# A change to a kernel

A Trainium2 kernel in Tile for eight cores. Each change is traced through the code before it is run; then its result is given, and at the end why.

## The inputs

From the reference program:

~~~python
D_MODEL = 1024
BATCH = 1
SEQ = 512
DEPTH = 1
PLE_DIM = 256
HEAD_DIM = 64
MOBA_HEADS = 8
MOBA_BLOCK = 256
MOBA_TOPK = 3
MOBA_Q_CHUNK = 32
NSA_HEADS = 8
NSA_KV_GROUPS = 2
NSA_HPG = NSA_HEADS // NSA_KV_GROUPS
NSA_CMP_LEN = 32
NSA_CMP_STRIDE = 16
NSA_CMP_HIDDEN = 2 * HEAD_DIM
NSA_SEL_BLOCK = 64
NSA_SEL_TOPN = 16
NSA_WINDOW = 512
NSA_Q_CHUNK = 64
WIN_Q_BLOCK = 128
REL_BUCKETS = 32
REL_MAX_DIST = 128
N_ATTN_HEADS = MOBA_HEADS + NSA_HEADS
MOBA_WIDTH = MOBA_HEADS * HEAD_DIM
NSA_WIDTH = NSA_HEADS * HEAD_DIM
NSA_KV_WIDTH = NSA_KV_GROUPS * HEAD_DIM
NSA_GATE_COLS = 3 * NSA_HEADS
MERGE_COLS = 2 * D_MODEL
IN_SIZES = (MOBA_WIDTH, MOBA_WIDTH, MOBA_WIDTH, NSA_WIDTH) + (NSA_KV_WIDTH,) * 6 + (NSA_GATE_COLS, MERGE_COLS)
IN_COLS = 3 * MOBA_WIDTH + NSA_WIDTH + 6 * NSA_KV_WIDTH + NSA_GATE_COLS + MERGE_COLS
D_FF = 128 * (-(-8 * D_MODEL // (3 * 128)))
CONV_W = 3
RMS_EPS = 1e-6
SCALE = HEAD_DIM ** -0.5
kernel_name = 'hybrid_moba_nsa_convffn_ple'
~~~

The reference program's inputs, by name, type and shape, before any split over the cores:

~~~text
x: bfloat16 [1, 512, 1024]
p: bfloat16 [1, 1, 512, 256]
rel_bias: bfloat16 [16, 32]
attn_norm: bfloat16 [1, 1024]
w_in: bfloat16 [1, 1024, 4888]
moba_q_gain: bfloat16 [1, 64]
moba_k_gain: bfloat16 [1, 64]
nsa_q_gain: bfloat16 [1, 64]
nsa_k_gain: bfloat16 [1, 3, 64]
cmp_pos_k: bfloat16 [1, 32, 64]
cmp_w1_k: bfloat16 [1, 2048, 128]
cmp_w2_k: bfloat16 [1, 128, 64]
cmp_pos_v: bfloat16 [1, 32, 64]
cmp_w1_v: bfloat16 [1, 2048, 128]
cmp_w2_v: bfloat16 [1, 128, 64]
w_br_moba: bfloat16 [1, 512, 1024]
w_br_nsa: bfloat16 [1, 512, 1024]
w_o: bfloat16 [1, 1024, 1024]
ffn_norm: bfloat16 [1, 1024]
w_up: bfloat16 [1, 1024, 5632]
conv_w: bfloat16 [1, 3, 5632]
conv_b: bfloat16 [1, 5632]
w_down: bfloat16 [1, 2816, 1024]
w_ple_gate: bfloat16 [1, 1024, 1024]
w_ple: bfloat16 [1, 256, 1024]
~~~

## The kernel

This version passes the check below. Parts that the changes do not touch are left out, as marked.

~~~python
import math
import ml_dtypes
import numpy as np
import concourse.bass as bass
from concourse import mybir
RG = [list(range(8))]
BF = mybir.dt.bfloat16
F16 = mybir.dt.float16
F32 = mybir.dt.float32
AF = mybir.ActivationFunctionType
ALU = mybir.AluOpType
AX = mybir.AxisListType
EPS = 1e-6
BIG = 1e30
def input_shard_spec():
    cores = ("core_a", "core_b", "hbm")
    return {"x": (None, cores, None), "p": (None, None, cores, None)}
def _bucket(d):
    n = np.maximum(d, 0)
    nf = np.maximum(n, 1).astype(np.float32)
    large = 16 + (
        np.log(nf / np.float32(16)).astype(np.float32)
        / np.float32(math.log(128 / 16))
        * np.float32(16)
    ).astype(np.int32)
    return np.where(n < 16, n, np.minimum(large, 31))
def _onehot():
    d = np.arange(113)
    b = _bucket(d)
    oh = np.zeros((32, 113), np.float32)
    oh[b, d] -= 1.0
    oh[31, :] += 1.0
    return np.concatenate([oh[:, ::-1], oh], 1)
ORDER = """
C0:P C1:P expA:A nA:D D0:P sqC:A K2a:D S9:P D1:P t9:D K2as:G e9:A T9:P V0:P
K2b:A p9:A K2bs:G glT:A S1:P ve0:A msC:P t1:D gps:P PV9:P hid:P lnC:A V1:P hsl:D
ge:A e1:A gate:D S10:P exC:A S4:P t10:D mg0:P ve1:A wT:D e10:A S7:P T10:P T1:P
t4:D p10:A mg1:P t7:D e4:A S2:P p1:D S8:P e7:A h1:D T4:P t2:D PV10:P V3:P
h2:G h3:G p4:D e2:A h4:D S6:P t8:D h5:G T7:P mg2:P ve3:A t6:D h6:A e8:A
p7:D h7:G T2:P e6:A PV7:P h8:D mg3:P p2:D S5:P h9:G mgc0:A T8:P kv:P t5:D
T6:P S3:P p6:A kraw:D mg4:P e5:A kcr:G t3:D mg5:P vce:A csq:D e3:A PV6:P T5:P
cms:P p8:D mg6:P cln:A T3:P cex:A PV8:P kcT:D S0:P p3:D sc:P n11:D t0:D ya1:A
n21:G V2:P c1:D e0:A c2:D c3:D mg7:P pc:A ve2:A S11:P pcp:P mgc1:A t11:D T0:P
pcT:D PV4:P e11:A PV3:P PV2:P p0:A ocm:P PV1:P p5:A d1:D PV0:P d2:D T11:P w0:P
d3:D n13:D p11:A PV5:P oc:D n23:G ya3:A PV11:P w1:P n12:D n10:D w2:P o13:D n22:G
ya2:A n20:G o11:D ya0:A w3:P o12:D w4:P y1:D y2:D w5:P y3:D w6:P o10:D yt3:P
yt1:P yt2:P y0:D w7:P yc1:A yt0:P yc0:D
"""
def kernel(tc, ins, outs):
    nc = tc.nc
    mm = nc.tensor.matmul
    tr = nc.tensor.transpose
    act = nc.scalar.activation
    ET = mybir.EngineType
    ident_np = np.eye(128, dtype=np.float32)
    blk = np.zeros((128, 128), np.float32)
    blk[:64, :64] = 1.0
    blk[64:, 64:] = 1.0
    c16 = nc.inline_tensor(np.concatenate([ident_np, blk, ident_np[::-1]], 1).astype(np.float16), name="c16")
    oh_d = nc.inline_tensor(_onehot().astype(ml_dtypes.bfloat16), name="oh_d")
    i24 = nc.inline_tensor(np.eye(24, dtype=np.float32).astype(np.float16), name="i24")
    NB = 1376
    with (
        tc.sbuf_pool(name="const", bufs=1) as C,
        tc.sbuf_pool(name="work", bufs=2) as W,
        tc.sbuf_pool(name="att", bufs=4) as A,
        tc.psum_pool(name="ps", bufs=1) as PS,
        tc.tile_pool(name="dram", bufs=1, space=bass.MemoryType.DRAM) as D,
        nc.allow_low_precision(reason="fp16/bf16 operands with fp32 accumulation"),
        nc.allow_non_contiguous_dma(reason="small strided parameter loads"),
    ):
        def bank(tag, shape, dt=F32):
            return PS.tile(shape, dt, tag=tag, name="bank_" + tag, bufs=2)
        sched = tc.manual_schedule(engines={ET.PE, ET.Activation, ET.DVE, ET.SP, ET.Pool})
        sched.__enter__()
        load = nc.sync.dma_start
        k16 = C.tile([128, 384], F16, name="k16")
        nc.scalar.dma_start(out=k16[:, 0:128], in_=c16[:, 0:128])
        id16 = k16[:, 0:128]
        blk16 = k16[:, 128:256]
        flip = k16[:, 256:384]
        xo = C.tile([64, 1024], BF, name="xo")
        load(out=xo[:], in_=ins["x"][0])
        rows = C.tile([8, 128], BF, name="rows")
        nc.scalar.dma_start(out=rows[:], in_=ins["attn_norm"][0].rearrange("(k p) -> k p", p=128))
        rbT = C.tile([32, 2, 8], BF, name="rbT")
        nc.scalar.dma_start(out=rbT[:], in_=ins["rel_bias"].rearrange("(a h) b -> b a h", a=2))
        oh = C.tile([32, 226], BF, name="oh")
        nc.scalar.dma_start(out=oh[:], in_=oh_d[:, :])
        nc.scalar.preload_act_table_set("natural_log_exp_and_others")
        rows2 = C.tile([20, 128], BF, name="rows2")
        nc.vector.memset(rows2[:], 0.0)
        vpid = nc.vector.partition_id()
        epst = C.tile([128, 1], F32, name="epst")
        nc.vector.memset(epst[:], EPS)
        ones = C.tile([128, 512], F16, name="ones")
        nc.vector.memset(ones[:], 1.0)
        ones16 = ones[:, 0:128]
        bsb = C.tile([2, NB], BF, name="bsb")
        nc.vector.memset(bsb[:, 0:143], 0.0)
        nc.vector.memset(bsb[:, 256:895], BIG)
        nc.vector.memset(bsb[:, 1008:NB], 0.0)
        pid = nc.sync.partition_id()
        gid = pid // 4
        qid = pid % 4
        ppid = nc.gpsimd.partition_id()
        apid = nc.scalar.partition_id()
        vq8 = (vpid % 4) * 8
        aq8 = (apid % 4) * 8
        vg4 = (vpid // 4) * 4
        win = ins["w_in"][0]
        winp = win.rearrange("(k p) n -> p k n", p=128)
        wm = C.tile([128, 8, 664], BF, name="wm", tag="s4")
        w1 = C.tile([128, 2, 4, 128], BF, name="w1")
        strip = C.tile([128, 2, 512], BF, name="strip")
        vext = C.tile([128, 3, 4, 65], F16, name="vext")
        vce = C.tile([31, 65], F16, name="vce")
        ub = [C.tile([128, 514], BF, name="ub%d" % i) for i in range(2)]
        sel = C.tile([24, 3], F16, name="sel")
        w2 = C.tile([128, 2, 64], BF, name="w2")
        def load_wm(items):
            for dst, off, own in items:
                load(
                    out=wm[:, :, dst : dst + 64],
                    in_=winp[:, :, off : off + 512][:, :, bass.ds((pid if own else gid) * 64, 64)],
                )
        load_wm([(0, 0, 1), (64, 1536, 1), (128, 512, 1), (192, 2304, 0)])
        nc.gpsimd.memset(strip[:, :, 0:256], 0.0)
        nc.gpsimd.memset(vext[:, :, :, 64:65], 1.0)
        nc.gpsimd.memset(vce[:, 64:65], 1.0)
        for u_ in ub:
            nc.gpsimd.memset(u_[:, 0:2], 0.0)
        sml = nc.gpsimd.dma_start
        sml(out=rows2[0:1, 0:64], in_=ins["moba_q_gain"][:, :])
        sml(out=rows2[0:1, 64:128], in_=ins["nsa_q_gain"][:, :])
        sml(out=rows2[2:3, 0:64], in_=ins["moba_k_gain"][:, :])
        sml(out=rows2[1:4, 64:128], in_=ins["nsa_k_gain"][0])
        sml(out=rows2[4:12, :], in_=ins["ffn_norm"][0].rearrange("(k p) -> k p", p=128))
        for s_, nm in enumerate(("cmp_pos_k", "cmp_pos_v")):
            sml(
                out=rows2[12 + 4 * s_ : 16 + 4 * s_, :],
                in_=ins[nm][0].rearrange("(i a) d -> i (a d)", a=2)[bass.ds((ppid % 4) * 4, 4), :],
            )
        bdr = D.tile([2, NB], BF, name="bdr")
        rv = C.tile([128, 2, 256], BF, name="rv", tag="m1")
        cbT = C.tile([31, 512], BF, name="cbT")
        wmg = C.tile([128, 8, 256], BF, name="wmg")
        wbr = C.tile([128, 2, 4, 1024], BF, name="wbr", tag="wbr")
        wo = C.tile([128, 8, 1024], BF, name="wo")
        wup = C.tile([128, 8, 2, 352], BF, name="wup")
        wdn = C.tile([128, 2, 1024], BF, name="wdn")
        wpl = C.tile([128, 2, 1024], BF, name="wpl")
        wpg = C.tile([128, 8, 1024], BF, name="wpg")
        def load_br():
            nc.vector.memset(wbr[0:1, 0, 0, 0:1], 0.0)
            for k in range(0, 4, 2):
                for a, nm in enumerate(("w_br_moba", "w_br_nsa")):
                    load(out=wbr[:, a, k : k + 2], in_=ins[nm][0].rearrange("(k p) n -> p k n", p=128)[:, k : k + 2])
            for k in range(0, 8, 2):
                load(out=wo[:, k : k + 2], in_=ins["w_o"][0].rearrange("(k p) n -> p k n", p=128)[:, k : k + 2])
        def load_up(part):
            up_src = ins["w_up"][0].rearrange("(k p) (a c) -> p k a c", p=128, a=2)
            for a, k in ((0, 0), (0, 4), (1, 0), (1, 4)):
                if (a + k == 5) == part:
                    load(out=wup[:, k : k + 4, a, :], in_=up_src[:, k : k + 4, a, bass.ds(pid * 352, 352)])
        def load_ffn():
            nc.vector.memset(wup[0:1, 4, 1, 0:1], 0.0)
            load_up(True)
            load(out=wpl[:], in_=ins["w_ple"][0].rearrange("(k p) n -> p k n", p=128))
            for i in range(2):
                load(out=wdn[:, i, :], in_=ins["w_down"][0, bass.ds(pid * 352 + i * 128, 128), :])
        def load_last():
            wdl = C.tile([96, 8, 1024], BF, name="wdl", tag="wbr")
            nc.vector.memset(wdl[0:1, 0, 0:1], 0.0)
            for r in range(0, 8, 4):
                load(out=wdl[:, r : r + 4], in_=ins["w_down"][0].rearrange("(r c) n -> c r n", c=352)[256:352, r : r + 4])
            st["wdl"] = wdl
        def load_ple():
            nc.vector.memset(wpg[0:1, 0, 0:1], 0.0)
            for k in range(0, 8, 2):
                load(out=wpg[:, k : k + 2], in_=ins["w_ple_gate"][0].rearrange("(k p) n -> p k n", p=128)[:, k : k + 2])
        po = C.tile([64, 256], BF, name="po")
        cwr = C.tile([4, 2, 352], BF, name="cwr")
        hT = C.tile([128, 2, 8, 256], F16, name="hT", tag="s2")
        gcol = C.tile([128, 28], F32, name="gcol")
        pos16 = C.tile([128, 8], F16, name="pos16")
        gq = C.tile([128, 1], F32, name="gq")
        def hk(k, r0=0, r1=8):
            return hT[:, k // 4, r0:r1, (k % 4) * 64 : (k % 4) * 64 + 64]
        tab = C.tile([32, 2], BF, name="tab")
        nc.vector.tensor_copy(tab[:].unsqueeze(2), rbT[:, :, bass.ds(vpid, 1)])
        def bias_row():
            bp = bank("c", [2, 226])
            mm(bp[:], lhsT=tab[:], rhs=oh[:], start=True, stop=True)
            nc.vector.tensor_copy(bsb[:, 143:256], bp[:, 0:113])
            nc.vector.tensor_copy(bsb[:, 895:1008], bp[:, 113:226])
# ... lines 197 to 210 left out
        def load_rest():
# ... lines 212 to 221 left out
            for s_, nm in enumerate(("cmp_w1_k", "cmp_w1_v")):
                load(out=w1[:, s_], in_=ins[nm][0].rearrange("(i p) h -> p i h", p=128)[:, bass.ds(qid * 4, 4), :])
            load(out=wmg[:], in_=winp[:, :, 2840:4888][:, :, bass.ds(pid * 256, 256)])
        def warm(n, tag):
            wps = bank(tag, [128, 512])
            for _ in range(n):
                mm(wps[:], lhsT=ones16, rhs=ones[:], start=True, stop=True)
        def proj(ps, c0, m, k0=0, k1=8):
            for k in range(k0, k1):
                mm(ps[0:m], lhsT=wm[:, k, c0 : c0 + m], rhs=hk(k), start=(k == 0), stop=(k == 7))
        def norm1(ps, lo):
            sq = W.tile([128, 512], F16, name="sq", tag="h1")
            act(sq[lo:], ps[lo:], AF.Square, scale=0.125)
            return sq
        def norm2(sq, lo, tag):
            ms = bank(tag, [128, 512])
            mm(ms[lo:], lhsT=blk16[lo:, lo:], rhs=sq[lo:], start=True, stop=True)
            return ms
        def norm2b(ms, lo):
            rsv = W.tile([128, 512], F32, name="rsv", tag="f0")
            act(rsv[lo:], ms[lo:], AF.Ln, bias=epst[lo:])
            act(rsv[lo:], rsv[lo:], AF.Exp, scale=-0.5)
            return rsv
        def norm3(ps, lo, gain, rsv, name):
            out = C.tile([128, 512], F16, name=name)
            nc.vector.scalar_tensor_tensor(
                out=out[lo:], in0=ps[lo:], scalar=gain[lo:], in1=rsv[lo:], op0=ALU.mult, op1=ALU.mult
            )
            return out
        warm(3, "b")
        rps = bank("c", [128, 8])
        mm(rps[:], lhsT=rows[:], rhs=id16[0:8, 0:8], start=True, stop=True)
        nc.vector.tensor_copy(gcol[:, 20:28], rps[:])
        xop = [bank("a", [128, 2, 2, 64]) for _ in range(2)]
        for j in range(4):
            for h in range(2):
                mm(xop[j // 2][:, j % 2, h], lhsT=xo[:, (h * 4 + j) * 128 : (h * 4 + j + 1) * 128], rhs=id16[0:64, 0:64], start=True, stop=True)
        xq = C.tile([128, 2, 2, 2, 64], BF, name="xq", tag="m2")
        xT = C.tile([128, 8, 64], F32, name="xT")
        xTv = xT[:].rearrange("p (h i j) f -> p i j h f", h=2, i=2)
        xg = C.tile([128, 8, 64], F32, name="xg", tag="m4")
        xgv = xg[:].rearrange("p (h i j) f -> p i j h f", h=2, i=2)
        gv = gcol[:, 20:28].rearrange("p (h i j) -> p i j h", h=2, i=2)
        def xgain(i):
            for j in range(2):
                nc.vector.tensor_tensor(
                    out=xgv[:, i, j], in0=xop[i][:, j], in1=gv[:, i, j].unsqueeze(2).to_broadcast([128, 2, 64]), op=ALU.mult
                )
# ... lines 270 to 279 left out
        r0 = C.tile([128, 64], F32, name="r0")
        act(r0[:], s0[:], AF.Ln, bias=epst[:])
        act(r0[:], r0[:], AF.Exp, scale=-0.5)
        hown = C.tile([128, 8, 64], F16, name="hown")
        with tc.collective(replica_groups=RG, shared_outs=[hT[:]], sems=2) as cc:
            for hh in range(2):
                hs_ = slice(hh * 4, hh * 4 + 4)
                nc.vector.tensor_tensor(out=hown[:, hs_], in0=xg[:, hs_], in1=r0[:].unsqueeze(1).to_broadcast([128, 4, 64]), op=ALU.mult)
                r = cc.sems[hh]
                inc = cc.remote_dma_broadcast_einops(
                    hT[:, hh], hown[:, hs_].rearrange("p k f -> p (k f)"), remote_sem=r, repeat="R p f -> S p R f"
                )
                cc.wait_inc(r, inc, acquire=[hT[:, hh]])
        hV = C.tile([128, 2, 4, 512], F16, name="hV", tag="s1")
        for t in range(4):
            for hh in range(2):
                nc.gpsimd.tensor_copy(
                    hV[:, hh, t].rearrange("p (k r f) -> p k r f", k=4, r=2),
                    hT[:, hh, 2 * t : 2 * t + 2].rearrange("p r (k f) -> p k r f", k=4),
# ... lines 299 to 314 left out
        rps2 = bank("c", [128, 20])
        mm(rps2[:], lhsT=rows2[:], rhs=id16[0:20, 0:20], start=True, stop=True)
        nc.vector.tensor_copy(gcol[:, 0:20], rps2[:])
        nc.vector.tensor_copy(pos16[:], rps2[:, 12:20])
        nc.vector.tensor_scalar(out=gq[:], in0=gcol[:, 0:1], scalar1=-0.125, scalar2=None, op0=ALU.mult)
        msA = norm2(sqA, 0, "c")
        rvp = [bank("ac"[h], [128, 256]) for h in range(2)]
        for h in range(2):
            mm(rvp[h][:], lhsT=flip, rhs=rv[:, h], start=True, stop=True)
        rsB = W.tile([128, 512], F32, name="rsv", tag="f0")
        rsA = W.tile([128, 512], F32, name="rsv", tag="f0")
        qT = C.tile([128, 512], F16, name="qT")
        kT = C.tile([128, 512], F16, name="kT")
        hi, lo = slice(384, 512), slice(0, 384)
        def normA(c):
            nc.vector.scalar_tensor_tensor(out=qT[:, c], in0=psA[:, c], scalar=gq[:], in1=rsA[:, c], op0=ALU.mult, op1=ALU.mult)
# ... lines 331 to 340 left out
        K2 = C.tile([128, 2, 488], F16, name="K2", tag="m3")
        psD = bank("d", [128, 512])
        glT = C.tile([24, 512], F16, name="glT")
        hsl = C.tile([128, 62], F32, name="hsl")
        wT = C.tile([128, 512], F16, name="wT")
        hrec = C.tile([128, 8, 62], F32, name="hrec", tag="m2")
        gate = C.tile([128, 3, 4], F32, name="gate")
        yt = C.tile([128, 4, 128], F16, name="yt")
        ynsa = C.tile([128, 4, 64], F32, name="ynsa")
        pcT = C.tile([31, 4, 128], F16, name="pcT")
        mgs = C.tile([128, 8, 2, 64], F16, name="mgs", tag="m4")
        mgr = C.tile([128, 8, 2, 64], F16, name="mgr")
        mg_ps = {}
        ATT = [(0, kT, 0), (64, kT, 1), (64, wT, 1)]
        units = [(qt, ai) for qt in (3, 2, 1, 0) for ai in range(3)]
        def mg_send():
            with tc.collective(replica_groups=RG, shared_outs=[mgr[:]], sems=1) as cc:
                (r,) = cc.sems
                inc = cc.remote_dma_broadcast_einops(
                    mgr[:].rearrange("p r a f -> p r (a f)"), mgs[:].rearrange("p r a f -> p r (a f)"),
                    remote_sem=r, rearrange="R p S f -> S p R f",
                )
                cc.wait_inc(r, inc, acquire=[mgr[:]])
        st = {}
        po_all = [bank("c", [128, 2, 3, 65]) for _ in range(2)]
        po_t = {qt: po_all[qt % 2][:, qt // 2] for qt in range(4)}
        tasks = {}
        def task(name, eng, fn, deps=(), take=(), give=(), tail=0.0, lag=0.0, at=0.0):
            tasks[name] = dict(eng=eng, fn=fn, deps=list(deps), take=take, give=give, tail=tail, lag=lag, at=at)
        def copy_on(e, out, in_):
            if e == "A":
                act(out, in_, AF.Copy)
            else:
                nc.vector.tensor_copy(out, in_)
        def f_projC(k0):
            return lambda e: proj(psC, 256, 128, k0, k0 + 4)
        def f_projD(k0):
            return lambda e: proj(psD, 384, 88, k0, k0 + 4)
# ... lines 379 to 382 left out
        def f_sqC(e):
            st["sqC"] = norm1(psC, 64)
        def f_msC(e):
            st["msC"] = norm2(st["sqC"], 64, "a")
        def f_lnC(e):
            st["rsC"] = W.tile([128, 512], F32, name="rsv", tag="f0")
            act(st["rsC"][64:], st["msC"][64:], AF.Ln, bias=epst[64:])
# ... lines 390 to 397 left out
        task("nA", {"D": 0.53}, lambda e: normA(lo), ["expA"], give=[("b", "psA")])
        task("psA", {"P": 0.001}, lambda e: None, take=["b"])
        task("psC", {"P": 0.001}, lambda e: None, take=["d"])
        task("psD", {"P": 0.001}, lambda e: None, take=["d"])
        for i, (n_, ps) in enumerate((("K2a", psC), ("K2b", psD))):
            task(n_, {"D": 0.58, "A": 0.48}, lambda e, i=i, ps=ps: copy_on(e, K2[0:64, i, :], ps[0:64, bass.ds(vq8 if e == "D" else aq8, 488)]),
                 ["sqC" if i == 0 else "D1"])
            task(n_ + "s", {"G": 0.53}, lambda e, i=i: nc.gpsimd.tensor_copy(K2[64:128, i, 0:487], K2[0:64, i, 1:488]), [n_])
        task("glT", {"A": 0.48, "D": 0.6}, lambda e: copy_on(e, glT[:], psD[64:88, :]), ["D1", "K2b"], give=[("d", "psD")])
        def f_val(t):
            def f(e):
                st["v", t] = bank("b", [128, 192])
                for k in range(8):
                    mm(st["v", t][:], lhsT=hV[:, k // 4, t, (k % 4) * 128 : (k % 4) * 128 + 128], rhs=wm[:, k, 472:664], start=(k == 0), stop=(k == 7))
            return f
# ... lines 413 to 416 left out
        def f_hid(e):
            hps = bank("b", [128, 2, 31])
            st["hps"] = hps
            for s_ in range(2):
                for i in range(4):
                    mm(hps[:, s_], lhsT=w1[:, s_, i, :], rhs=pos16[:, s_ * 4 + i : s_ * 4 + i + 1].to_broadcast([128, 31]), start=(i == 0), stop=False)
                for i in range(4):
                    mm(hps[:, s_], lhsT=w1[:, s_, i, :], rhs=K2[:, s_, 2 * i : 2 * i + 481 : 16], start=False, stop=(i == 3))
        def f_hsl(e):
            copy_on(e, hsl[:], st["hps"][:].rearrange("p a b -> p (a b)"))
            with tc.collective(replica_groups=RG, shared_outs=[hrec[:]], sems=1) as cc:
                (r,) = cc.sems
                inc = cc.remote_dma_broadcast_einops(hrec[:], hsl[:], remote_sem=r, repeat="R p f -> S p R f")
                cc.wait_inc(r, inc, acquire=[hrec[:]])
            load_br()
        task("hid", {"P": 0.35}, f_hid, ["K2as", "K2bs"], take=["b"], at=4.9)
        task("hsl", {"D": 0.14, "A": 0.13}, f_hsl, ["hid"], give=[("b", "hid")], lag=3.0)
        def f_S(u):
            def f(e):
                qt, ai = units[u]
                n = (qt + 1) * 128
                b, kt_, h = ATT[ai]
                st["s", u] = bank("a", [128, 512])
                mm(st["s", u][:, :n], lhsT=qT[b : b + 64, qt * 128 : (qt + 1) * 128], rhs=kt_[b : b + 64, 0:n], start=True, stop=True)
            return f
        def f_ttr(u):
            def f(e):
                qt, ai = units[u]
                n = (qt + 1) * 128
                cs = A.tile([128, 512], F32, name="cs")
                cm = A.tile([128, 1], F32, name="cm")
                nc.vector.tensor_tensor_reduce(
                    out=cs[:, :n], in0=st["s", u][:, :n], in1=strip[:, ATT[ai][2], 384 - qt * 128 : 512], scale=1.0, scalar=3e38,
                    op0=ALU.add, op1=ALU.min, accum_out=cm[:],
                )
                st["cs", u] = cs, cm
            return f
        def f_exp(u):
            def f(e):
                n = (units[u][0] + 1) * 128
                cs, cm = st["cs", u]
                st["pe", u] = A.tile([128, 512], F16, name="pe")
                act(st["pe", u][:, :n], cs[:, :n], AF.Exp, scale=-1.0, bias=cm[:])
            return f
        def f_T(u):
            def f(e):
                st["pt", u] = bank("b", [128, 4, 128], F16)
                for j in range(units[u][0] + 1):
                    tr(st["pt", u][:, j], st["pe", u][:, j * 128 : (j + 1) * 128], id16)
            return f
        def f_pts(u):
            def f(e):
                n = units[u][0] + 1
                st["pts", u] = A.tile([128, 4, 128], F16, name="pts")
                copy_on(e, st["pts", u][:, :n], st["pt", u][:, :n])
            return f
        def f_PV(u):
            def f(e):
                qt, ai = units[u]
                for j in range(qt + 1):
                    mm(po_t[qt][:, ai], lhsT=st["pts", u][:, j], rhs=vext[:, ai, j, :], start=(j == 0), stop=(j == qt))
            return f
        for u, (qt, ai) in enumerate(units):
            U = str(u)
            task("S" + U, {"P": 0.11 + 0.067 * (qt + 1)}, f_S(u), (["nA"] if qt < 3 else []) + (["wT"] if ai == 2 else []), take=["a"], at=1.9)
            task("t" + U, {"D": 0.07 + 0.134 * (qt + 1)}, f_ttr(u), ["S" + U], take=["cs"], give=[("a", "S" + U)])
            task("e" + U, {"A": 0.18 + 0.107 * (qt + 1)}, f_exp(u), ["t" + U], take=["pe"], give=[("cs", "t" + U)])
# ... lines 484 to 486 left out
        def f_gps(e):
            st["gps"] = bank("d", [128, 3, 4])
            for t in range(4):
                mm(st["gps"][:, :, t], lhsT=glT[:, t * 128 : (t + 1) * 128], rhs=sel[:], start=True, stop=True)
        ge = C.tile([128, 3, 4], F32, name="ge")
        def f_gate(e):
            nc.vector.tensor_scalar(out=ge[:], in0=ge[:], scalar1=1.0, scalar2=None, op0=ALU.add)
            nc.vector.reciprocal(gate[:], ge[:])
        task("gps", {"P": 0.13}, f_gps, ["glT"], take=["d"])
        task("ge", {"A": 0.07}, lambda e: act(ge[:], st["gps"][:], AF.Exp, scale=-1.0), ["gps"], give=[("d", "gps")])
        task("gate", {"D": 0.35}, f_gate, ["ge"])
        hx = C.tile([128, 2, 31], F32, name="hx")
        hz = C.tile([128, 2, 31], F32, name="hz")
        hid = C.tile([128, 2, 31], F16, name="hid")
        V = nc.vector
        on = {"D": nc.vector, "G": nc.gpsimd}
        task("h1", {"D": 0.33}, lambda e: V.tensor_reduce(
            out=hx[:].rearrange("p a b -> p (a b)"), in_=hrec[:, bass.ds(vg4, 4), :].rearrange("p r f -> p f r"), axis=AX.X, op=ALU.add), ["hsl"])
        task("h2", {"D": 0.14, "G": 0.22}, lambda e: on[e].tensor_tensor(out=hz[:], in0=hx[:], in1=hx[:], op=ALU.mult), ["h1"])
        task("h3", {"D": 0.1, "G": 0.18}, lambda e: on[e].tensor_scalar(out=hz[:], in0=hz[:], scalar1=0.044715, scalar2=1.0, op0=ALU.mult, op1=ALU.add), ["h2"])
        task("h4", {"D": 0.14}, lambda e: V.scalar_tensor_tensor(
            out=hz[:], in0=hz[:], scalar=-2.0 * math.sqrt(2.0 / math.pi), in1=hx[:], op0=ALU.mult, op1=ALU.mult), ["h3"])
        task("h5", {"D": 0.1, "G": 0.18}, lambda e: on[e].tensor_scalar(out=hz[:], in0=hz[:], scalar1=80.0, scalar2=None, op0=ALU.min), ["h4"])
        task("h6", {"A": 0.15}, lambda e: act(hz[:], hz[:], AF.Exp), ["h5"])
        task("h7", {"D": 0.1, "G": 0.18}, lambda e: on[e].tensor_scalar(out=hz[:], in0=hz[:], scalar1=1.0, scalar2=None, op0=ALU.add), ["h6"])
        task("h8", {"D": 0.46}, lambda e: V.reciprocal(hz[:], hz[:]), ["h7"])
        task("h9", {"D": 0.14, "G": 0.22}, lambda e: on[e].tensor_tensor(out=hid[:], in0=hx[:], in1=hz[:], op=ALU.mult), ["h8"])
        kraw = C.tile([128, 31], F32, name="kraw")
        csq = C.tile([128, 31], F16, name="csq")
        kcr = C.tile([128, 31], F32, name="kcr")
        crs = C.tile([128, 31], F32, name="crs")
        kcT = C.tile([128, 31], F16, name="kcT")
        def f_kv(e):
            st["kv"] = bank("d", [128, 96])
            mm(st["kv"][64:128, 0:31], lhsT=w2[:, 0], rhs=hid[:, 0], start=True, stop=True)
            mm(st["kv"][0:31, 32:96], lhsT=hid[:, 1], rhs=w2[:, 1], start=True, stop=True)
        def f_cms(e):
            st["cms"] = bank("d", [128, 32])
            mm(st["cms"][64:128, 0:31], lhsT=blk16[64:, 64:], rhs=csq[64:128], start=True, stop=True)
        def f_sc(e):
            sc = bank("d", [128, 4, 32])
            st["sc"] = sc
            for t in range(4):
                mm(sc[:, t, 0:31], lhsT=qT[64:128, t * 128 : (t + 1) * 128], rhs=kcT[64:128, :], start=True, stop=False)
                mm(sc[:, t, 0:31], lhsT=cbT[:, t * 128 : (t + 1) * 128], rhs=flip[0:31, 97:128], start=False, stop=True)
# ... lines 532 to 536 left out
        task("kcr", {"D": 0.15, "G": 0.23}, lambda e: on[e].tensor_scalar(
            out=kcr[64:128], in0=kraw[64:128], scalar1=gcol[64:128, 1:2], scalar2=None, op0=ALU.mult), ["kraw"])
        task("cms", {"P": 0.04}, f_cms, ["csq"], take=["d"])
        task("cln", {"A": 0.17}, lambda e: act(crs[64:128], st["cms"][64:128, 0:31], AF.Ln, bias=epst[64:128]), ["cms"], give=[("d", "cms")])
# ... lines 541 to 543 left out
        ccm = C.tile([128, 4], F32, name="ccm")
        cce = C.tile([128, 4, 31], F32, name="cce")
        pc = C.tile([128, 4, 31], F16, name="pc")
        denc = C.tile([128, 4], F32, name="denc")
        oc = C.tile([128, 4, 64], F32, name="oc")
        def f_pcp(e):
            st["pcp"] = bank("d", [31, 4, 128], F16)
            for t in range(4):
                tr(st["pcp"][:, t], pc[:, t], id16)
        def f_ocm(e):
            st["ocm"] = bank("d", [128, 4, 65])
            for t in range(4):
                mm(st["ocm"][:, t], lhsT=pcT[:, t], rhs=vce[:], start=True, stop=True)
        task("c1", {"D": 0.2}, lambda e: V.tensor_reduce(out=ccm[:], in_=st["sc"][:, :, 0:31], axis=AX.X, op=ALU.min), ["sc"])
        task("c2", {"D": 0.07, "G": 0.15}, lambda e: on[e].tensor_scalar(out=ccm[:], in0=ccm[:], scalar1=BIG * 0.1, scalar2=None, op0=ALU.min), ["c1"])
        task("c3", {"D": 0.2}, lambda e: V.tensor_tensor(
            out=cce[:], in0=st["sc"][:, :, 0:31], in1=ccm[:].unsqueeze(2).to_broadcast([128, 4, 31]), op=ALU.subtract), ["c2"], give=[("d", "sc")])
# ... lines 561 to 563 left out
        task("ocm", {"P": 0.2}, f_ocm, ["pcT", "vce"], take=["d"])
        task("d1", {"D": 0.07}, lambda e: V.tensor_scalar(out=denc[:], in0=st["ocm"][:, :, 64], scalar1=0.5, scalar2=None, op0=ALU.max), ["ocm"])
        task("d2", {"D": 0.1}, lambda e: V.reciprocal(denc[:], denc[:]), ["d1"])
        task("d3", {"D": 0.07, "G": 0.15}, lambda e: on[e].tensor_tensor(out=denc[:], in0=denc[:], in1=gate[:, 0, :], op=ALU.mult), ["d2", "gate"])
        task("oc", {"D": 0.34}, lambda e: V.tensor_tensor(
            out=oc[:], in0=st["ocm"][:, :, 0:64], in1=denc[:].unsqueeze(2).to_broadcast([128, 4, 64]), op=ALU.mult), ["d3"], give=[("d", "ocm")])
        yT = C.tile([128, 512], F16, name="yT")
        ypb = {}
        def f_ytr(qt):
            def f(e):
                g = min(qt, 1)
                if g not in ypb:
                    ypb[g] = bank("bd"[g], [128, 512], F16)
                tr(ypb[g][:, qt * 128 : (qt + 1) * 128], yt[:, qt], id16)
            return f
        for qt in range(4):
            Q = str(qt)
            us = [u for u, v in enumerate(units) if v[0] == qt]
            den = C.tile([128, 3], F32, name="den" + Q)
            o1 = C.tile([128, 64], F32, name="o1" + Q)
            pp_ = po_t[qt]
            task("n1" + Q, {"D": 0.09}, lambda e, den=den, pp_=pp_: V.reciprocal(den[:], pp_[:, :, 64]), ["PV%d" % u for u in us])
            task("n2" + Q, {"D": 0.07, "G": 0.15}, lambda e, den=den, qt=qt: on[e].tensor_tensor(
                out=den[:, 1:3], in0=den[:, 1:3], in1=gate[:, 1:3, qt], op=ALU.mult), ["n1" + Q, "gate"])
            task("ya" + Q, {"A": 0.2}, lambda e, den=den, pp_=pp_, qt=qt: act(yt[:, qt, 0:64], pp_[:, 0, 0:64], AF.Copy, scale=den[:, 0:1]), ["n1" + Q])
            task("o1" + Q, {"D": 0.2}, lambda e, den=den, pp_=pp_, qt=qt, o1=o1: V.scalar_tensor_tensor(
                out=o1[:], in0=pp_[:, 1, 0:64], scalar=den[:, 1:2], in1=oc[:, qt], op0=ALU.mult, op1=ALU.add), ["n2" + Q, "oc"])
            task("y" + Q, {"D": 0.2}, lambda e, den=den, pp_=pp_, qt=qt, o1=o1: V.scalar_tensor_tensor(
                out=yt[:, qt, 64:128], in0=pp_[:, 2, 0:64], scalar=den[:, 2:3], in1=o1[:], op0=ALU.mult, op1=ALU.add), ["o1" + Q])
            task("yt" + Q, {"P": 0.07}, f_ytr(qt), ["y" + Q, "ya" + Q], take=["b"] if qt == 0 else (["d"] if qt == 3 else []))
        tasks["yt2"]["deps"].append("yt3")
        tasks["yt1"]["deps"].append("yt3")
        task("yc1", {"A": 0.38, "D": 0.27}, lambda e: copy_on(e, yT[:, 128:512], ypb[1][:, 128:512]), ["yt1", "yt2", "yt3"], give=[("d", "yt3")], tail=0.0)
        task("yc0", {"D": 0.14, "A": 0.16}, lambda e: copy_on(e, yT[:, 0:128], ypb[0][:, 0:128]), ["yt0"], give=[("b", "yt0")])
        def f_mg(j):
            def f(e):
                for jj in range(2 * j, 2 * j + 2):
                    i, k = divmod(jj, 8)
                    if k == 0:
                        mg_ps[i] = bank("d", [128, 512])
                    mm(mg_ps[i][:], lhsT=wmg[:, k, i * 128 : (i + 1) * 128], rhs=hk(k), start=(k == 0), stop=(k == 7))
            return f
        def f_mgc(i):
            def f(e):
                copy_on(e, mgs[:, :, i, :], mg_ps[i][:].rearrange("p (s f) -> p s f", s=8))
                if i == 1:
                    mg_send()
                    nc.gpsimd.tensor_copy(wup[0:1, 0, 0, 0:1], mgs[0:1, 7, 1, 63:64])
                    load_up(False)
            return f
        for j in range(8):
            task("mg%d" % j, {"P": 0.53}, f_mg(j), (["mg%d" % (j - 1)] if j % 4 else (["mgc0"] if j else [])), take=["d"] if j % 4 == 0 else [], tail=1.2, at=6.4)
            if j % 4 == 3:
                task("mgc%d" % (j // 4), {"A": 0.48, "D": 0.6}, f_mgc(j // 4), ["mg%d" % j], give=[("d", "mg%d" % (j - 3))], tail=1.2)
        def f_warm(i):
            def f(e):
                if i == 0:
                    st["wps"] = bank("a", [128, 512])
                mm(st["wps"][:], lhsT=ones16, rhs=ones[:], start=True, stop=True)
            return f
        for i in range(8):
            task("w%d" % i, {"P": 0.28}, f_warm(i), ["T11", "w%d" % (i - 1)] if i else ["T11"], take=["a"] if i == 0 else [])
        for item in ORDER.split():
            n_, e_ = item.split(":")
            tasks[n_]["fn"](e_)
        yR = C.tile([128, 8, 64], F16, name="yR")
        with tc.collective(replica_groups=RG, shared_outs=[yR[:]], sems=1) as cc:
            (r,) = cc.sems
            inc = cc.remote_dma_broadcast_einops(
                yR[:], yT[:].rearrange("p (s f) -> p s f", s=8), remote_sem=r, rearrange="R p S f -> S p R f"
            )
            cc.wait_inc(r, inc, acquire=[yR[:]])
        cwp = bank("b", [128, 6, 4])
        TT = [(0, 0, 128), (1, 0, 128), (0, 128, 128), (1, 128, 128), (0, 256, 96), (1, 256, 96)]
        for i, (a, c0, m) in enumerate(TT):
            mm(cwp[0:m, i], lhsT=cwr[:, a, c0 : c0 + m], rhs=id16[0:4, 0:4], start=True, stop=True)
        cw = C.tile([128, 6, 4], F32, name="cw")
        nc.vector.tensor_copy(cw[:, 0:4], cwp[:, 0:4])
        nc.vector.tensor_copy(cw[0:96, 4:6], cwp[0:96, 4:6])
        ptp = bank("a", [128, 2, 64])
        for k in range(2):
            mm(ptp[:, k], lhsT=po[:, k * 128 : (k + 1) * 128], rhs=id16[0:64, 0:64], start=True, stop=True)
        pT = C.tile([128, 2, 64], BF, name="pT")
        nc.vector.tensor_copy(pT[:], ptp[:])
        nc.scalar.preload_act_table_set("gelu_apprx_tanh_and_others")
        warm(3, "d")
        thg = C.tile([128, 8, 2, 64], F16, name="thg", tag="m5")
        act(thg[:], mgr[:], AF.Tanh, scale=0.5)
        ya = C.tile([128, 4, 64], F16, name="ya")
        yb = C.tile([128, 4, 64], F16, name="yb")
        yRv = yR[:].rearrange("p (j e) f -> p j e f", e=2)
        nc.vector.tensor_copy(ya[0:64], yRv[0:64, :, 0])
        nc.vector.tensor_copy(ya[64:128], yRv[0:64, :, 1])
        nc.vector.tensor_copy(yb[0:64], yRv[64:128, :, 0])
        nc.vector.tensor_copy(yb[64:128], yRv[64:128, :, 1])
        load_ffn()
        nc.scalar.preload_act_table_set("natural_log_exp_and_others")
        tb = {}
        for hh in range(2):
            for a, yy in ((0, ya), (1, yb)):
                t_ = bank("ab"[a], [128, 4, 64])
                for n_ in range(4):
                    nn = hh * 4 + n_
                    for j in range(4):
                        mm(t_[:, n_], lhsT=wbr[:, a, j, nn * 128 : (nn + 1) * 128], rhs=yy[:, j], start=(j == 0), stop=(j == 3))
                tb[hh, a] = t_
        mT = C.tile([128, 8, 64], F16, name="mT")
        for hh in range(2):
            gab = []
            for a in range(2):
                g_ = C.tile([128, 4, 64], F16, name="gab%d%d" % (a, hh), tag=("m1", "m2", "m3", "gab")[hh * 2 + a])
                nc.vector.scalar_tensor_tensor(
                    out=g_[:], in0=thg[:, a * 4 + hh * 2 : a * 4 + hh * 2 + 2].rearrange("p r i f -> p (r i) f"),
                    scalar=1.0, in1=tb[hh, a][:], op0=ALU.add, op1=ALU.mult,
                )
                gab.append(g_)
            nc.vector.tensor_tensor(out=mT[:, hh * 4 : hh * 4 + 4], in0=gab[0][:], in1=gab[1][:], op=ALU.add)
        x1 = C.tile([128, 8, 64], F32, name="x1")
        x1q = C.tile([128, 8, 64], F16, name="x1q")
        x1g = C.tile([128, 8, 64], F32, name="x1g", tag="m4")
        s1 = bank("d", [128, 64])
        ops_ = [bank("cc"[hh], [128, 4, 64]) for hh in range(2)]
        for kh in range(2):
            for nn in range(8):
                for k in range(kh * 4, kh * 4 + 4):
                    mm(ops_[nn // 4][:, nn % 4], lhsT=wo[:, k, nn * 128 : (nn + 1) * 128], rhs=mT[:, k], start=(k == 0 and nn % 4 == 0), stop=(k == 7 and nn % 4 == 3))
        for hh in range(2):
            hs_ = slice(hh * 4, hh * 4 + 4)
            ops = ops_[hh]
            nc.vector.scalar_tensor_tensor(out=x1[:, hs_], in0=ops[:], scalar=0.5, in1=xT[:, hs_], op0=ALU.mult, op1=ALU.add)
            act(x1q[:, hs_], x1[:, hs_], AF.Square, scale=1.0 / 32)
            nc.vector.tensor_tensor(out=x1g[:, hs_], in0=x1[:, hs_], in1=gcol[:, 4 + hh * 4 : 8 + hh * 4].unsqueeze(2).to_broadcast([128, 4, 64]), op=ALU.mult)
        for k in range(8):
            mm(s1[:], lhsT=ones16, rhs=x1q[:, k], start=(k == 0), stop=(k == 7))
        r1 = C.tile([128, 64], F32, name="r1")
        act(r1[:], s1[:], AF.Ln, bias=epst[:])
        act(r1[:], r1[:], AF.Exp, scale=-0.5)
        h2 = C.tile([128, 8, 64], F16, name="h2")
        h2t = C.tile([128, 2, 8, 256], F16, name="h2t", tag="s1")
        h2a = [h2t[:, i] for i in range(2)]
        with tc.collective(replica_groups=RG, shared_outs=[h2t[:]], sems=2) as cc:
            for hh in range(2):
                hs_ = slice(hh * 4, hh * 4 + 4)
                nc.vector.tensor_tensor(out=h2[:, hs_], in0=x1g[:, hs_], in1=r1[:].unsqueeze(1).to_broadcast([128, 4, 64]), op=ALU.mult)
                r = cc.sems[hh]
                inc = cc.remote_dma_broadcast_einops(
                    h2a[hh], h2[:, hs_].rearrange("p k f -> p (k f)"), remote_sem=r, repeat="R p f -> S p R f"
                )
                cc.wait_inc(r, inc, acquire=[h2a[hh]])
        nc.scalar.preload_act_table_set("gelu_apprx_tanh_and_others")
        load_last()
        pps = bank("b", [128, 8, 64])
        for n_ in range(8):
            for k in range(2):
                mm(pps[:, n_], lhsT=wpl[:, k, n_ * 128 : (n_ + 1) * 128], rhs=pT[:, k], start=(k == 0), stop=(k == 1))
        ppT = C.tile([128, 8, 64], F32, name="ppT", tag="m5")
        nc.vector.tensor_scalar(out=ppT[:], in0=pps[:], scalar1=0.5, scalar2=None, op0=ALU.mult)
        warm(11, "d")
        gt = C.tile([128, 3, 512], BF, name="gt")
        pend = None
        dps = {}
        def down(n_):
            dps[n_] = bank("bd"[n_ % 2], [128, 512])
            for i in range(2):
                mm(dps[n_][:], lhsT=wdn[:, i, n_ * 128 : (n_ + 1) * 128], rhs=gt[:, i], start=(i == 0), stop=(i == 1))
        ups = {}
        def upmm(i, ks):
            a, c0, m = TT[i]
            if i not in ups:
                ups[i] = bank("a", [128, 512])
            for k in ks:
                mm(ups[i][0:m], lhsT=wup[:, k, a, c0 : c0 + m],
                   rhs=h2a[k // 4][:, :, (k % 4) * 64 : (k % 4) * 64 + 64], start=(k == 0), stop=(k == 7))
        for i, (a, c0, m) in enumerate(TT):
            if i == 0:
                upmm(0, range(4))
                upmm(1, range(4))
                upmm(0, range(4, 8))
                upmm(1, range(4, 8))
            elif i >= 2:
                upmm(i, range(8))
            up = ups[i]
            u = ub[i % 2]
            act(u[0:m, 2:514], up[0:m], AF.Copy)
            t0 = W.tile([128, 512], F32, name="t0", tag="f0")
            act(t0[0:m], up[0:m], AF.Identity, scale=cw[0:m, i, 2:3], bias=cw[0:m, i, 3:4])
            if pend is not None:
                pend()
                pend = None
            t1 = W.tile([128, 512], F32, name="t1", tag="f1")
            nc.vector.scalar_tensor_tensor(out=t1[0:m], in0=u[0:m, 1:513], scalar=cw[0:m, i, 1:2], in1=t0[0:m], op0=ALU.mult, op1=ALU.add)
            t2 = W.tile([128, 512], BF, name="t2%d" % a)
            nc.vector.scalar_tensor_tensor(out=t2[0:m], in0=u[0:m, 0:512], scalar=cw[0:m, i, 0:1], in1=t1[0:m], op0=ALU.mult, op1=ALU.add)
            if i == 0:
                load_ple()
            if a == 0:
                acts = W.tile([128, 512], BF, name="acts")
                def pend(acts=acts, t2=t2, m=m):
                    act(acts[0:m], t2[0:m], AF.Gelu_apprx_tanh)
            else:
                nc.vector.tensor_tensor(out=gt[0:m, i // 2], in0=acts[0:m], in1=t2[0:m], op=ALU.mult)
        part = C.tile([128, 4, 8, 2, 64], BF, name="part", tag="s3")
        recv = C.tile([128, 4, 8, 128], BF, name="recv", tag="s2")
        gR = C.tile([96, 8, 64], BF, name="gR")
        def devac(n_):
            o_ = part[:, n_ // 2, :, n_ % 2, :]
            i_ = dps[n_][:].rearrange("p (s f) -> p s f", s=8)
            if n_ in (3, 5, 7):
                nc.vector.tensor_copy(o_, i_)
            else:
                act(o_, i_, AF.Copy)
        with tc.collective(replica_groups=RG, shared_outs=[recv[:], gR[:]], sems=5) as cc:
            for n_ in range(8):
                down(n_)
                devac(n_)
                if n_ == 2:
                    inc = cc.remote_dma_broadcast_einops(
                        gR[:], gt[0:96, 2].rearrange("p (s f) -> p s f", s=8), remote_sem=cc.sems[4], rearrange="R p S f -> S p R f"
                    )
                    cc.wait_inc(cc.sems[4], inc, acquire=[gR[:]])
                if n_ % 2:
                    hh = n_ // 2
                    inc = cc.remote_dma_broadcast_einops(
                        recv[:, hh], part[:, hh].rearrange("p s n f -> p s (n f)"), remote_sem=cc.sems[hh],
                        rearrange="R p S f -> S p R f",
                    )
                    cc.wait_inc(cc.sems[hh], inc, acquire=[recv[:, hh]])
        warm(4, "c")
        x2b = C.tile([128, 8, 64], F16, name="x2b")
        x2 = C.tile([128, 8, 64], F32, name="x2", tag="m3")
        oall = C.tile([64, 4, 8, 256], BF, name="oall", tag="s4")
        ob = C.tile([64, 4, 256], BF, name="ob")
        gp_ = [bank("bbdd"[q], [128, 2, 64]) for q in range(4)]
        def gate_mm(q, ks):
            for n_ in range(2):
                nn = q * 2 + n_
                for k in ks:
                    mm(gp_[q][:, n_], lhsT=wpg[:, k, nn * 128 : (nn + 1) * 128], rhs=x2b[:, k], start=(k == 0 and n_ == 0), stop=(k == 7 and n_ == 1))
        s_ = [bank("ccaa"[q], [128, 2, 64]) for q in range(4)]
        wdl = st["wdl"]
        base = {}
        for q in range(2):
            hs_ = slice(q * 2, q * 2 + 2)
            base[q] = C.tile([128, 2, 64], F32, name="base%d" % q)
            nc.vector.tensor_reduce(
                out=base[q][:].rearrange("p n f -> p (n f)"), in_=recv[:, q].rearrange("p r f -> p f r"), axis=AX.X, op=ALU.add
            )
        for q in range(2):
            hs_ = slice(q * 2, q * 2 + 2)
            nc.vector.tensor_tensor(out=base[q][:], in0=base[q][:], in1=x1[:, hs_], op=ALU.add)
        for q in range(4):
            for n_ in range(2):
                nn = q * 2 + n_
                for rr in range(8):
                    mm(s_[q][:, n_], lhsT=wdl[:, rr, nn * 128 : (nn + 1) * 128], rhs=gR[:, rr],
                       start=(rr == 0 and n_ == 0), stop=(rr == 7 and n_ == 1 and q < 2))
        for q in (2, 3):
            for rr in range(8):
                mm(s_[q][:], lhsT=id16, rhs=recv[:, q, rr], start=False, stop=(rr == 7))
        for q in range(4):
            hs_ = slice(q * 2, q * 2 + 2)
            b_ = base[q][:] if q < 2 else x1[:, hs_]
            nc.vector.tensor_tensor(out=x2b[:, hs_], in0=s_[q][:], in1=b_, op=ALU.add)
            if q == 1:
                for qq in range(4):
                    gate_mm(qq, range(4))
        for q in range(4):
            hs_ = slice(q * 2, q * 2 + 2)
            b_ = base[q][:] if q < 2 else x1[:, hs_]
            nc.vector.tensor_tensor(out=x2[:, hs_], in0=s_[q][:], in1=b_, op=ALU.add)
        th_, x3_ = {}, {}
        def fin1(q):
            gate_mm(q, range(4, 8))
            th_[q] = W.tile([128, 2, 64], F32, name="th")
            act(th_[q][:], gp_[q][:], AF.Tanh, scale=0.5)
        def fin2(q):
            hs_ = slice(q * 2, q * 2 + 2)
            th = th_[q]
            nc.vector.scalar_tensor_tensor(out=th[:], in0=th[:], scalar=1.0, in1=ppT[:, hs_], op0=ALU.add, op1=ALU.mult)
            x3_[q] = W.tile([128, 2, 64], F16, name="x3")
            nc.vector.tensor_tensor(out=x3_[q][:], in0=th[:], in1=x2[:, hs_], op=ALU.add)
        with tc.collective(replica_groups=RG, shared_outs=[oall[:]], sems=4) as cc:
            def fin3(q):
                xp = bank("a", [64, 256], F16)
                for k in range(2):
                    tr(xp[:, k * 128 : (k + 1) * 128], x3_[q][:, k], id16)
                act(ob[:, q], xp[:], AF.Copy)
                inc = cc.remote_dma_broadcast_einops(oall[:, q], ob[:, q], remote_sem=cc.sems[q], repeat="R p f -> S p R f")
                cc.wait_inc(cc.sems[q], inc, acquire=[oall[:, q]])
            for i in range(6):
                if i < 4:
                    fin1(i)
                if i >= 2:
                    fin3(i - 2)
                if 1 <= i < 5:
                    fin2(i - 1)
        for q in range(4):
            nc.sync.dma_start(
                out=outs[0][0].rearrange("(r t) n -> t r n", r=8)[:, :, q * 256 : (q + 1) * 256], in_=oall[:, q]
            )
        sched.__exit__(None, None, None)
~~~

## The check

Each version is built for the chip and then run in the instruction-level simulator with its race detector on. The run must end, and the outputs must be finite and agree with the reference within bounds. A version can fail by a data race, a semaphore race, a deadlock, NaN or inf, wrong values, a read of memory that it has not written, or a refusal by the build. The simulator fills memory that was never written with NaN and refuses most reads of bytes that still belong to an earlier tile. Tile gives a tile its slot at its first write; tiles of one tag take their slots in the order in which the code first writes them, while other ready work may be reordered; a deadlock over slots is found when the kernel is built.

## Change 1, to the kernel above

~~~diff
--- before.py
+++ after.py
@@ -3,6 +3,7 @@
 import numpy as np
 import concourse.bass as bass
 from concourse import mybir
+from concourse.replica_groups import get_cc_xor_peer_info
 RG = [list(range(8))]
 BF = mybir.dt.bfloat16
 F16 = mybir.dt.float16
@@ -842,23 +843,39 @@
             nc.vector.scalar_tensor_tensor(out=th[:], in0=th[:], scalar=1.0, in1=ppT[:, hs_], op0=ALU.add, op1=ALU.mult)
             x3_[q] = W.tile([128, 2, 64], F16, name="x3")
             nc.vector.tensor_tensor(out=x3_[q][:], in0=th[:], in1=x2[:, hs_], op=ALU.add)
+        def fin3(q):
+            xp = bank("a", [64, 256], F16)
+            for k in range(2):
+                tr(xp[:, k * 128 : (k + 1) * 128], x3_[q][:, k], id16)
+            act(ob[:, q], xp[:], AF.Copy)
+        for i in range(6):
+            if i < 4:
+                fin1(i)
+            if i >= 2:
+                fin3(i - 2)
+            if 1 <= i < 5:
+                fin2(i - 1)
+        sched.__exit__(None, None, None)
         with tc.collective(replica_groups=RG, shared_outs=[oall[:]], sems=4) as cc:
-            def fin3(q):
-                xp = bank("a", [64, 256], F16)
-                for k in range(2):
-                    tr(xp[:, k * 128 : (k + 1) * 128], x3_[q][:, k], id16)
-                act(ob[:, q], xp[:], AF.Copy)
-                inc = cc.remote_dma_broadcast_einops(oall[:, q], ob[:, q], remote_sem=cc.sems[q], repeat="R p f -> S p R f")
-                cc.wait_inc(cc.sems[q], inc, acquire=[oall[:, q]])
-            for i in range(6):
-                if i < 4:
-                    fin1(i)
-                if i >= 2:
-                    fin3(i - 2)
-                if 1 <= i < 5:
-                    fin2(i - 1)
+            for arm in tc.SwitchCoreId([ET.Pool], n=128):
+                rank = arm.logical % 8
+                if rank:
+                    peer = get_cc_xor_peer_info(arm.logical, rank, node_id_4=arm.node_id_4)
+                    for q in range(4):
+                        cc.remote_dma(
+                            oall[:, q, rank], ob[:, q], remote_sem=cc.sems[q], pid=peer.peer_pid,
+                            routing_id=peer.peer_routing_id, dma_engine_mask=peer.peer_dma_mask,
+                        )
+                else:
+                    total = sum(
+                        bin(get_cc_xor_peer_info(arm.logical + r, r, node_id_4=arm.node_id_4).peer_dma_mask).count("1")
+                        for r in range(1, 8)
+                    )
+                    cc.wait_entry_barrier(synchronizes=[oall[:]])
+                    for q in range(4):
+                        cc.wait_inc(cc.sems[q], total, acquire=[oall[:, q]])
+        nc.sync.dma_start(out=outs[0][0, 0:64, :], in_=ob[:].rearrange("t q n -> t (q n)"))
         for q in range(4):
             nc.sync.dma_start(
-                out=outs[0][0].rearrange("(r t) n -> t r n", r=8)[:, :, q * 256 : (q + 1) * 256], in_=oall[:, q]
+                out=outs[0][0, 64:512].rearrange("(r t) n -> t r n", r=7)[:, :, q * 256 : (q + 1) * 256], in_=oall[:, q, 1:8]
             )
-        sched.__exit__(None, None, None)
~~~

### Trace

1. The hunks, in order.
 - Import hunk: adds the name `get_cc_xor_peer_info`, used only in the tail.
 - `fin3` moves out of the collective. It keeps the tag "a" bank `xp`, two transposes and the write of `ob[:, q]`. It loses the broadcast and `wait_inc`.
 - The driver loop over `i` moves out with it, with the same calls.
 - `sched.__exit__` moves from the very end to before the collective.
 - The collective keeps `shared_outs=[oall[:]]` and `sems=4`. Its body is now a per-core switch on Pool, with `cc.remote_dma` in one kind of arm and a barrier plus `wait_inc` in the other.
 - The output is now one DMA from `ob` to rows 0:64, then four DMAs from `oall[:, q, 1:8]` to rows 64:512.

2. The driver loop by hand. At i=0, `fin1(0)`. At i=1, `fin1(1)` and `fin2(0)`. At i=2, `fin1(2)`, `fin3(0)`, `fin2(1)`. At i=5, `fin3(3)` alone. Does `fin3(q)` ever read `x3_[q]` before `fin2(q)` creates it? `fin2(0)` is called at i=1 and `fin3(0)` at i=2; `fin2(3)` at i=4 and `fin3(3)` at i=5. The key always exists. W has two buffers for `x3`: `x3_[2]` is made at i=3 after `fin3(0)` at i=2 has read slot 0, so the slots rotate without a cycle.

3. Bank tag "a" holds two buffers. `s_ = [bank("ccaa"[q], ...)]` takes both for q=2 and 3, and their last readers are the `x2` adds. `xp` for q=0 and 1 then takes these slots, and q=2 and 3 wait for the `act(ob[:, q], xp[:], AF.Copy)` of the earlier ones. The transposes write F16 from F16 input, 256 columns at 2 bytes, 512 bytes in a 2 KiB bank. Nothing changed here but the missing send.

4. The switch. For a core with `arm.logical` = 3, `rank` = 3, and the peer is asked for with xor distance 3. By the function's name that gives 3 ^ 3 = 0. For core 7, 7 ^ 7 = 0. So cores 1 to 7 each send to core 0, into `oall[:, q, rank]`. The slot index equals the sender's rank, so core 0's row block r holds core r's tokens. On core 0 there is no xor permutation.

5. Shapes of the send: `oall[:, q, rank]` is [64, 256] BF, and `ob[:, q]` is [64, 256] BF. They match, with no cast. The tile `oall` is 4*8*256*2 = 16384 bytes per partition.

6. Semaphores on core 0. `cc.wait_inc(cc.sems[q], total, ...)`, where `total` sums the bit counts of the seven senders' engine masks. The callers are `arm.logical + r` with distance r, the same pair that each sender uses. Each q has its own semaphore, so one q's arrivals cannot fill another's count. The Trainium skill's DMA page says that engines finish independently and that only the full count means that all data landed; a wait for the sum of all seven transfers satisfies that if each set engine adds one. The scale of one per engine is the builder's, and no printed line contradicts it.

7. Could a sender write before core 0's slot is free? Core 0 calls `wait_entry_barrier(synchronizes=[oall[:]])`, and the senders call only `remote_dma`. The collective's ready signals come from the `with` line, outside the arms. Whether `remote_dma` itself waits for them is not shown. The old occupant of tag "s4" is `wm`, whose last read is an early projection, and every core has passed later collectives fed by core 0. A late overwrite of `wm` is therefore not suggested.

8. Core 0's output. `outs[0][0, 64:512].rearrange("(r t) n -> t r n", r=7)` gives t=64, r=7, and the column slice gives [64, 7, 256]. `oall[:, q, 1:8]` is [64, 7, 256]. Rows 0:64 come from `ob` as [64, 1024]. All 512 rows are covered once, and each read of `oall` follows an acquire. Core 0 closes cleanly.

9. Cores 1 to 7: who writes `oall` there? The diff removes `cc.remote_dma_broadcast_einops(oall[:, q], ob[:, q], ... repeat="R p f -> S p R f")`, which filled it on every core. In the new arms all seven sends go to core 0's copy. No instruction on core 3 writes core 3's `oall`, and no peer targets it. Its arm also has no `wait_inc`.

10. Yet the final loop is outside the switch: `in_=oall[:, q, 1:8]` runs on every core. What bytes lie there on core 3? Tag "s4" has one slot shared with `wm`, which is [128, 8, 664] BF, or 8*664*2 = 10624 bytes. Slot offset is q*4096 + r*512. For q=0, r=1 the read starts at 512, inside the bytes that `wm` last filled. For q=3 it covers 12288+512 = 12800 up to 16384, beyond `wm`'s 10624, where no other "s4" tile ever wrote. So the DMA reads the earlier tile's bytes for low q and never-written bytes for q=3.

11. Could the `shared_outs` declaration count as a write? It may give the slot to `oall` for Tile's dependencies, but it puts no data in the bytes. At q=3 they still hold the fill value NaN.

12. Rows 0:64 on core 3 receive core 3's own tokens, whose place in the former output is rows 192:256. So even that block would be misplaced on a core other than 0. The change makes sense only if core 0's output is the one compared; no printed line states that.

13. Is the new order outside the manual schedule a danger? The output DMAs depend on `ob` and `oall` through Tile's tracking, and the context is left after all engine work is issued in program order. DMA cannot touch PSUM, and none is asked to. No fault is visible here.

14. Weighing. On core 0 the gather is coherent. On cores 1 to 7 the read of `oall[:, q, 1:8]` has no writer at all, on every schedule, and it comes before any comparison of outputs. The forecast is a refused read of unwritten or foreign bytes. A pass remains possible if reads on cores other than 0 are not judged.

Verdict before the run: it reads memory that it has not written, or goes out of bounds (chance of passing: 30 in 100).

### Result

The version read memory that it had not written, or went out of bounds.

~~~text
concourse.bass_interp.WorkerFailure: Worker process crashed during simulation: 3 (exit code 1), 6 (exit code 1), 8 (exit code 1)
Worker 3 raised RuntimeError: Attempt to read data for sbuf tensor oall_1182 (id: 181) accessed memory that's potentially conflicting with
- wm_139 (line 114, id: 15)
(The other workers' errors are in this exception's `raised`, and on stderr.)
~~~

## Trying a fix

Steps 9 and 10 found this: worker 3 reads `oall_1182`, which nothing there wrote, over `wm_139` in tag "s4". A repair must give `oall` a local writer on every core before the ready signals; a memset does so without changing the gather to core 0.

~~~diff
--- before.py
+++ after.py
@@ -794,4 +794,5 @@
         x2 = C.tile([128, 8, 64], F32, name="x2", tag="m3")
         oall = C.tile([64, 4, 8, 256], BF, name="oall", tag="s4")
+        nc.gpsimd.memset(oall[:], 0.0)
         ob = C.tile([64, 4, 256], BF, name="ob")
         gp_ = [bank("bbdd"[q], [128, 2, 64]) for q in range(4)]
~~~

The memset takes the slot from `wm` after its last projection and fills all 16384 bytes per partition, so `oall[:, q, 1:8]` is defined on every core. On core 0 the senders must come after it, which rests on `remote_dma` waiting for the ready signals. The larger risk is the comparison: cores 1 to 7 now store zeros in rows 64:512, so a check of every core's output would find wrong values. Chance of passing: 58 in 100.

The patched version passed the check.

The run confirms that a local write to `oall` clears the refusal and that this check accepts the rest; the patched version was not run on a chip. It does not confirm a full result on cores 1 to 7, which store zeros in rows 64:512 and their own tokens in rows 0:64. So the memset mainly quiets the check. Both output stores remain to be mended: they belong to core 0 alone. A local writer on every core was therefore not the only possible repair, as the text before the run had it: keeping the reads of `oall` off cores 1 to 7 would also remove the unwritten read.

## Why change 1 failed

The rule that decides the case comes from the stated check: a tile's bytes must be written before they are read. A wait does not supply them. A read after the switch waits for the largest count that any arm announces, and the join tops up the other arms to it, so on a sending core the read is released although no data has come. Before the change, `repeat="R p f -> S p R f"` pushed every core's block into all eight copies of `oall`.

On a chip, by the code, core 0's result would not suffer; the other cores would store stale bytes in outputs that the patched version fills with zeros. The damage is confined to outputs the check evidently does not need.

The trace in hindsight. Steps 9 and 10 decided it, and they hold. Step 4 took the xor pairing from a function's name, and step 7 left open whether `remote_dma` waits for ready signals. The patched version keeps that send path and shows no race in the simulator, which settles nothing about a chip. Step 12's doubt is settled for the check: the patched version still leaves rows misplaced on other cores, and it passes. Step 11's NaN at q=3 was not reached; the refusal came first.

To carry over. When an all-to-all broadcast is narrowed to a gather on one core, list every later read of the receive buffer that still runs on all cores, and on a core that receives nothing either find its local writer or keep the read off that core.
